# A change to a kernel

A Trainium2 kernel in raw Bass. Each change is traced through the code before it is run; then its result is given, and at the end why.

## The inputs

From the reference program:

~~~python
D_MODEL = 1024
BATCH = 1
SEQ = 512
DEPTH = 1
PLE_DIM = 256
D_FF = 2816
MLA_HEADS = 8
MLA_NOPE = 64
MLA_ROPE = 32
MLA_QK = MLA_NOPE + MLA_ROPE
MLA_V = 64
MLA_Q_RANK = 256
MLA_KV_RANK = 128
ROPE_THETA = 10000.0
DIFF_HEADS = 4
DIFF_QK = 64
DIFF_V = 2 * DIFF_QK
MIX_WIDTH = MLA_HEADS * MLA_V + DIFF_HEADS * DIFF_V
IN_SIZES = (MLA_Q_RANK, MLA_KV_RANK, MLA_ROPE,
            DIFF_HEADS * 2 * DIFF_QK, DIFF_HEADS * 2 * DIFF_QK, DIFF_HEADS * DIFF_V)
N_IN = sum(IN_SIZES)
IN_OFFSETS = [int(v) for v in np.cumsum(IN_SIZES)[:-1]]
Q_BLOCK = 128
EPS = 1e-6
CHUNK = 64
N_META = 16
HEAD_DIM = 64
ROPE_DIM = HEAD_DIM // 4
ROPE_THETA_2 = 500000.0
SB_HEADS = 8
DSA_HEADS = 8
KV_LATENT = 128
NOPE_DIM = HEAD_DIM - ROPE_DIM
IDX_HEADS = 8
IDX_DIM = 64
TOPK_MAX = 256
N_GROUPS = 4
EXP_PER_GROUP = 8
N_EXPERTS = N_GROUPS * EXP_PER_GROUP
TOP_E = 2
D_EXPERT = 512
EXPERT_BLOCK = 128
NORM_EPS = 1e-6
SB_W = SB_HEADS * HEAD_DIM
DSA_W = DSA_HEADS * HEAD_DIM
def setup_inputs(seed=0):
    out = dict(first_inputs(seed))
    for name, value in second_inputs(seed + 1).items():
        if name != "x":
            out[name + "_2"] = value
    return out
def setup_inputs(seed=0):
    import zlib
    import numpy as np
    out = dict(_drawn_inputs(seed))
    spreads = {}
    factors = {'g_ffn1': 2.9,
     'g_q_lat': 8.0,
     'g_kv_lat': 4.904,
     'g_mla_q': 8.0,
     'g_mla_k': 7.337,
     'g_diff_q': 3.609,
     'g_diff_k': 3.032,
     'g_diff_sub': 3.057,
     'g_ffn2': 3.96,
     'g_ple_in': 6.951,
     'b_ple_gate': 6.067,
     'g_ple_out': 3.373,
     'norm_mix_g_2': 3.454,
     'b_group_2': 48.168,
     'b_router_2': 41.064,
     'norm_final_g_2': 8.1,
     'norm_ffn_g_2': 8.0}
    for name, (base, spread) in spreads.items():
        noise = np.random.default_rng([zlib.crc32(name.encode()), seed]).standard_normal(out[name].shape)
        drawn = base * np.exp(spread * noise) if base else spread * noise
        out[name] = __import__('jax').numpy.asarray(drawn.astype(out[name].dtype))
    for name, factor in factors.items():
        out[name] = (out[name] * factor).astype(out[name].dtype)
    return out
~~~

## The kernel

This version passes the check below. Parts that the changes do not touch are left out, as marked.

~~~python
from contextlib import ExitStack
import numpy as np
import concourse.bass as bass
from concourse import mybir
from concourse.bass import ds
F32 = mybir.dt.float32
I32 = mybir.dt.int32
U32 = mybir.dt.uint32
ALU = mybir.AluOpType
ACT = mybir.ActivationFunctionType
AX = mybir.AxisListType.X
P = 128
D = 1024
PLE_STAGE = 9
KD = D // P
S1 = 512
META = 16
S2 = S1 + META
# ... lines 19 to 24 stand in the diff
HEAD_SCALE = 64 ** -0.5
LAMBDA_INIT = 0.2
TOPK = 128
# ... lines 28 to 32 left out
class Geometry:
    def __init__(self, tokens, cuts):
        self.T, self.cuts, self.n = tokens, cuts, tokens // cuts
    def psum(self, PS, bank, lo=0, hi=P):
        if self.cuts == 1:
            return PS[lo:hi, bank, 0:self.n]
        return PS[lo:hi, bank:bank + 2, 0:self.n]
    def row(self, ap):
        if self.cuts == 1:
            return ap
        return ap.rearrange("p (c n) -> p c n", c=2)
    def matmul(self, nc, PS, bank, lhsT, rhs, start, stop, lo=0, m=P):
        for c in range(self.cuts):
            last = nc.tensor.matmul(PS[lo:lo + m, bank + c, 0:self.n], lhsT,
                                    rhs[:, c * self.n:(c + 1) * self.n], start=start, stop=stop)
        return last
G1 = Geometry(S1, 1)
G2 = Geometry(S2, 2)
# ... lines 51 to 53 left out
    def after(self, k=1):
        self.n += k
        return self.n
class Ring:
# ... lines 58 to 68 left out
    def loop_over(self, count, dmas=1):
        for s in range(2):
            self.loads[s] += 16 * dmas * count
# ... lines 72 to 78 stand in the diff
         ("router_bias", 36), ("lambda_q1", 64), ("lambda_k1", 64), ("lambda_q2", 64), ("lambda_k2", 64))
def gain_columns(inputs):
    def columns(a, times=1):
# ... lines 82 to 88 left out
    bias = np.concatenate([np.asarray(inputs["b_group_2"])[0], np.asarray(inputs["b_router_2"])[0]])
    got["router_bias"] = np.tile(bias[None], (P, 1))
    for n, _ in GAINS[-4:]:
        got[n] = np.tile(np.asarray(inputs[n]).reshape(1, 64), (P, 1))
    return np.concatenate([got[n] for n, _ in GAINS], axis=1)
def constants():
# ... lines 95 to 126 left out
    u = np.arange(896) - 384
    c["c_dist"] = np.abs(p[:, None] - u[None, :]).astype(f)
    c["c_slope"] = np.tile(-(2.0 ** (-8.0 * np.arange(1, 5) / 4)).astype(f)[None], (P, 1))
    t = np.arange(640)
# ... lines 131 to 136 stand in the diff
    c["c_g4"] = np.tile((4 - np.arange(4)).astype(f)[None], (P, 1))
    c["c_g8"] = np.tile((8 - np.arange(8)).astype(f)[None], (P, 1))
    e = np.arange(EXPERTS)
    c["c_pair0"] = np.tile((e % BASE).astype(f)[None], (P, 1))
# ... lines 141 to 144 left out
def program(nc, I, out, dbg=None, stop=99):
    ctx = ExitStack()
    with ctx:
        HT0, XN0, WS0, CONST0 = 0, 4224, 8448, 14592
        WORK0, WORDS = 16512, 53200
        M = ctx.enter_context(nc.sbuf_tensor("M", [P, WORDS], F32))
        PS = ctx.enter_context(nc.psum_tensor("PS", [P, 8, 512], F32))
        def at(off, *shape, rows=(0, P), dt=None):
            size = int(np.prod(shape))
            assert off + size <= WORDS, (off, size)
            ap = M[rows[0]:rows[1], off:off + size]
            if dt is not None:
                ap = ap.bitcast(dt)
            if len(shape) == 2:
                return ap.rearrange("p (a b) -> p a b", b=shape[1])
            if len(shape) == 3:
                return ap.rearrange("p (a b c) -> p a b c", b=shape[1], c=shape[2])
            return ap
        hT = at(HT0, KD, S2)
        h1 = hT[:, :, META:S2]
        xnT = at(XN0, KD, S2)
# ... lines 166 to 173 left out
        C = {n: const(w) for n, w in SHAPE_CONSTS}
# ... lines 175 to 177 left out
        ident = C["ident"]
# ... lines 179 to 189 left out
        def stage(eng, name):
            n = stage_no[name] = stage_no.get(name, 0) + 1
            eng.drain().then_inc(stage_done, 1)
            eng.wait_ge(stage_done, WORKERS * n)
# ... lines 194 to 197 left out
        def sems(*names):
            return [sem(n) for n in names]
        small_tiles = sem("small_tiles")
        def before_small(pe, w):
            if w < P:
                pe.sem_inc(small_tiles, 1)
# ... lines 204 to 206 left out
        credits = [(w_used[0], 1), (w_used[1], 1), (tp_free, 2), (ffh_ready, 2), (acc_free, 2)]
# ... lines 208 to 211 left out
        def after(e, s, k=1):
# ... lines 213 to 231 left out
        def norm_dve(dve, G, src, gain, dest=None, signal=True):
# ... lines 233 to 425 left out
        def job_pe(pe, jobs, n, end_chunk=None):
# ... lines 427 to 491 left out
        def v_act(act, dest, n=S1):
# ... lines 493 to 602 left out
            def scores(i, k, j):
                if j == 0:
                    pe.wait_ge(head_in, i * 2 + (k + 1))
                if isinstance(i, int) and i == 0 and k == 0 and j < 2:
                    pass
                else:
                    pe.wait_ge(p_ready, i * 8 + (4 * k + j))
                nc.tensor.matmul(PS[:, j % 2, :], Qs[0:96, k, j * P:(j + 1) * P], KT[0:96, ds(i * 2 + k, 1), :]
                                 if not isinstance(i, int) else KT[0:96, 2 * i + k, :],
                                 start=True, stop=True).then_inc(s_ready, 1)
# ... lines 613 to 680 left out
            def scores(i, k, j):
                if j == 0:
                    pe.wait_ge(d_in, i * 2 + (k + 1))
                if isinstance(i, int) and i == 0 and k == 0 and j < 2:
                    pass
                else:
                    pe.wait_ge(d_b, i * 16 + (2 * (4 * k + j - 1) + 1))
                for m in range(2):
                    rows = slice(64 * m, 64 * m + 64)
                    nc.tensor.matmul(PS[:, 2 * (j % 2) + m, :], Qs[rows, k, j * P:(j + 1) * P], Ks[rows, k, :],
                                     start=True, stop=True).then_inc(d_s, 1)
            def body(i, final):
                for k in range(2):
                    for j in range(4):
                        if j < 3:
                            scores(i, k, j + 1)
                        pe.wait_ge(d_pn, i * 8 + (4 * k + j + 1))
                        pe.wait_ge(d_copied, i * 8 + (4 * k + j + 1))
                        for t in range(4):
                            last = nc.tensor.transpose(PS[:, 4 + j % 2, t * P:(t + 1) * P],
                                                       P1[:, j % 2, t * P:(t + 1) * P], ident)
                        last.then_inc(d_pt, 1)
                        if j == 3 and not (final and k == 1):
                            scores(i if k == 0 else i + 1, 1 - k, 0)
                    pe.wait_ge(d_ofree, i * 2 + (k + 1))
                    pe.wait_ge(d_copied, i * 8 + (4 * k + 6))
                    for t in range(4):
                        last = nc.tensor.matmul(PS[:, 6, :], Vs[:, k, t * P:(t + 1) * P],
                                                PT[:, k, t * S1:(t + 1) * S1], start=t == 0, stop=t == 3)
                    last.then_inc(d_done, 1)
# ... lines 711 to 919 left out
        QB, KB = at(WORK0 + 7840, 4, S2), at(WORK0 + 9952, 4, S2)
        VB = at(WORK0 + 12064, 5, S1)
        QI, KI = at(WORK0 + 14624, 4, S2), at(WORK0 + 16736, S2)
        CKV, KR = at(WORK0 + 17264, S2), at(WORK0 + 17792, S2)
        WI = at(WORK0 + 18320, 5, 8)
        MB = at(WORK0 + 18400, 5, S2)
        YA, YB = at(WORK0 + 21040, 4, S2), at(WORK0 + 23152, 4, S2)
        cidk = at(WORK0 + 25264, S2)
        SCR = WORK0 + 25792
        R1, R2, R3 = at(SCR, 2, S2), at(SCR + 1056, 2, S2), at(SCR + 2112, 2, S2)
        KIW, KRW, CKVW = at(SCR + 3168, KD, P), at(SCR + 4192, KD, P), at(SCR + 5216, KD, P)
        WIW, WUK, WUV = at(SCR + 6240, KD, 8), at(SCR + 6304, 4 * P), at(SCR + 6816, S1)
# ... lines 932 to 936 left out
        c_out, r_x, r_rot, r_out, v2_ready, v2_free = sems("c_out", "r_x", "r_rot", "r_out", "v2_ready", "v2_free")
        ck_ready, ck_out = sems("ck_ready", "ck_out", )
# ... lines 939 to 943 left out
        def proj2_sp(sp):
# ... lines 945 to 965 left out
            for c in range(2):
                s, ready, use = ring.chunk()
# ... lines 968 to 973 stand in the diff
            with pe.Fori(0, 4) as i:
# ... lines 975 to 1007 left out
            for c in range(2):
                s, ready, use = ring.chunk()
                pe.wait_ge(w_ready[s], ready)
                for t, (lo, w) in enumerate(TOK_TILES):
                    k = after("pe", v2_free)
                    pe.wait_ge(v2_free, k)
                    for a in range(KD):
                        last = nc.tensor.matmul(PS[0:w, 2 + (k - 1) % 2, 0:256], xnT[:, a, lo:lo + w],
# ... lines 1016 to 1033 stand in the diff
                pe.wait_ge(b_free, pair + 1)
                G2.matmul(nc, PS, 4 + 2 * (pair % 2), WUK[:, pair * P:(pair + 1) * P], CKV, True, True).then_inc(b_ready, 1)
        def proj2_act(act):
            ring = rings["act"]
            with act.Fori(0, 4) as i:
                for k in range(2):
                    s, ready, use = ring.looped(i, k)
                    act.wait_ge(w_used[s], use + 1)
                    nc.scalar.activation(G2.row((KA if k else QA)[:, ds(i, 1), :].rearrange("p a n -> p (a n)")),
                                         G2.psum(PS, 2 * k), ACT.Copy,
                                         scale=1.0 if k else HEAD_SCALE).then_inc(c_out, 1)
            ring.loop_over(4)
            with act.Fori(0, 4) as i:
                for k in range(2):
                    s, ready, use = ring.looped(i, k)
                    act.wait_ge(w_used[s], use + 1)
                    nc.scalar.activation(G2.row(R1[:, k, :]), G2.psum(PS, 2 * k), ACT.Copy).then_inc(r_x, 1)
            ring.loop_over(4)
            for k in range(2):
                act.wait_ge(ck_ready, k + 1)
                nc.scalar.activation(G2.row(R1[:, k, :]), G2.psum(PS, 2 * k), ACT.Copy).then_inc(r_x, 1)
            act.wait_ge(ck_ready, 3)
# ... lines 1056 to 1063 stand in the diff
                nc.scalar.activation(dest, PS[0:w, 2 + (k - 1) % 2, 0:n], ACT.Copy).then_inc(v2_free, 1)
        def rope2_dve(dve, k, wait, dest):
            dve.wait_ge(r_rot, wait)
            nc.vector.tensor_tensor(G2.row(R2[:, k, :]), G2.psum(PS, 4 + 2 * k), G2.row(sin2), ALU.mult)
            nc.vector.tensor_tensor(R3[:, k, :], R1[:, k, :], cos2, ALU.mult)
            dve.drain()
            nc.vector.tensor_tensor(dest, R2[:, k, :] if len(dest.shape) == 2 else R2[:, k:k + 1, :],
                                    R3[:, k, :] if len(dest.shape) == 2 else R3[:, k:k + 1, :],
                                    ALU.add).then_inc(r_out, 1)
        def proj2_dve(dve):
# ... lines 1074 to 1080 left out
            for k, dest in enumerate((KR, KI)):
                rope2_dve(dve, k, 8 + k + 1, dest)
            ring.chunk(), ring.chunk()
            dve.drain()
            for pair in range(4):
# ... lines 1086 to 1091 stand in the diff
        nones = at(SCR + 7504, P)
        t_in, t_done, t_z, t_ln, t_sp, t_zc, t_a, t_ofree = sems("t_in", "t_done", "t_z", "t_ln", "t_sp",
                                                                      "t_zc", "t_a", "t_ofree")
        credits += [(t_done, 1), (t_ofree, 1)]
        ORDER = (4, 3, 2, 1, 0)
        STEPS = [(k, kt) for k in range(2) for kt in ORDER]
        def spans(kt, lo=None):
# ... lines 1099 to 1108 left out
        def stick_pe(pe):
# ... lines 1110 to 1119 left out
            with pe.Fori(0, 4) as i:
                pe.wait_ge(t_in, i + 1)
                z(i, 0)
                for s, (k, kt) in enumerate(STEPS):
# ... lines 1124 to 1127 left out
                    bank = 2 * (s % 2)
# ... lines 1129 to 1154 left out
        def stick_pool(pool):
            with pool.Fori(0, 4) as i:
                pool.wait_ge(t_done, i * 2 + 1)
                nc.gpsimd.tensor_copy(Qp.rearrange("p (a n) -> p a n", a=1), QA[:, ds(i, 1), :])
                nc.gpsimd.tensor_copy(Kp.rearrange("p (a n) -> p a n", a=1), KA[:, ds(i, 1), :])
                nc.gpsimd.tensor_copy(Vp[:, 0:4, :], VA[:, 0:4, ds(i * P, P)])
                nc.gpsimd.tensor_copy(Vp[0:16, 4:5, :], VA[0:16, 4:5, ds(i * P, P)])
                pool.drain().then_inc(t_in, 1)
# ... lines 1163 to 1192 left out
        def stick_dve(dve):
            nc.vector.memset(nones, -1.0)
            dve.drain()
            with dve.Fori(0, 4) as i:
                for s, (k, kt) in enumerate(STEPS):
# ... lines 1198 to 1214 left out
                    elif kt == 3:
                        nc.vector.tensor_copy(SS[:, 0, lo:S2], SPT[:, s % 2, lo:S2])
                        dve.drain()
                        nc.vector.tensor_tensor(SS[0:16, 0, 512:528], SS[0:16, 0, 512:528], SS[0:16, 1, 512:528], ALU.add)
                    elif kt > 0:
                        new, old = (kt + 1) % 2, kt % 2
                        nc.vector.tensor_copy(SS[:, new, lo:lo + P], SPT[:, s % 2, lo:lo + P])
# ... lines 1222 to 1385 stand in the diff
        credits += [(m_sig, 2), (m_t, 4)]
# ... lines 1387 to 1456 left out
        def out_act(act):
            for n, (t, lo, w, half) in enumerate(HN_JOBS):
                act.wait_ge(hn_ready, n + 1)
                nc.scalar.activation(HN[0:w, t, 512 * half:512 * half + 512], PS[0:w, n % 2, :], ACT.Copy).then_inc(hn_free, 1)
# ... lines 1461 to 1465 left out
        def mix2_pool(pool):
# ... lines 1467 to 1495 stand in the diff
        RG0 = WS0
        XT_, HH, HTT = at(RG0, D), at(RG0 + 2048, S1), at(RG0 + 3072, S1)
        SG2, GROW = at(RG0 + 4096, S1), at(RG0 + 5120, D)
        XG, YO = at(HT0, D), at(HT0 + 2048, D)
# ... lines 1500 to 1532 left out
        rw_in, ss_set, rs5, un_ready, u_stored = sems("rw_in", "ss_set", "rs5", "un_ready", "u_stored")
        ut_ready, ut_out, lg_ready = sems("ut_ready", "ut_out", "lg_ready", )
        ge_in, ge_out, ex_in, ex_out = sems("ge_in", "ge_out", "ex_in", "ex_out")
        e_onehot, e_counted, slots_ready, buf_ready = sems("e_onehot", "e_counted", "slots_ready", "buf_ready")
        w1_in, w3_in, w2_in = ([sem(f"{n}{k}") for k in range(2)] for n in ("w1_in", "w3_in", "w2_in"))
        g_in, y_st = sems("g_in", "y_st")
        x_tp, x_cp, h_one, h_done, h_silu, h_mul, h_tp, h_cp, y_done, y_cp = sems(
            "x_tp", "x_cp", "h_one", "h_done", "h_silu", "h_mul", "h_tp", "h_cp", "y_done", "y_cp")
        comb_in, frs, fout = [sem(f"comb_in{t}") for t in range(5)], sem("frs"), sem("fout")
# ... lines 1542 to 1551 stand in the diff
            pool.drain()
            for c in range(2):
                lo = (BASE + 8 * c) * P
                pool.dma_start(y_dram[lo:lo + 8 * P, :].rearrange("(c p) d -> p c d", p=P),
                               ZERO.unsqueeze(1).to_broadcast([P, 8, D])).then_inc(y_zeroed, 16)
# ... lines 1557 to 1596 left out
                    nc.tensor.matmul(PS[:, 0, 32 * t:32 * t + 32], C["before"] if b == t else ones, ES[:, b, :],
                                     start=b == 0, stop=b == t)
# ... lines 1599 to 1723 left out
        def experts_sp(sp):
# ... lines 1725 to 1745 left out
            with sp.Fori(0, last) as i:
                pair(i + (BASE - 1), [sp.value_load(EBI[0:1, k, ds(i, 1)], min_val=0, max_val=EXPERTS - 1)
# ... lines 1748 to 1754 stand in the diff
                nc.gpsimd.tensor_copy(IDX, BT[:, b:b + 1] if isinstance(b, int) else BT[:, ds(b, 1)])
                pool.drain()
                nc.gpsimd.indirect_dma_start(
                    out=XG, out_offset=None, in_=u_dram,
                    in_offset=bass.IndirectOffsetOnAxis(ap=IDX.bitcast(U32), axis=0)).then_inc(g_in, 16)
# ... lines 1760 to 1764 left out
        def experts_pe(pe):
            def transpose_rows(gathered):
# ... lines 1767 to 1773 stand in the diff
                    last = nc.tensor.matmul(PS[ROWS * k:ROWS * k + ROWS, bank, :],
# ... lines 1775 to 1789 left out
                last.then_inc(h_done, 1)
# ... lines 1791 to 1797 stand in the diff
                for k in range(2):
# ... lines 1799 to 1825 left out
        def experts_dve(dve):
# ... lines 1827 to 1833 left out
            def turned(i):
                dve.wait_ge(h_tp, i + 1)
                nc.vector.tensor_copy(HTT, PS[:, 4, :]).then_inc(h_cp, 1)
# ... lines 1837 to 1981 left out
    I = {n: nc.dram_tensor(n, a.shape, F32, kind="ExternalInput").ap() for n, a in arrays.items()}
# ... lines 1983 to 1999 left out
~~~

## The check

Each version is built for the chip and then run in the instruction-level simulator with its race detector on. The run must end, and the outputs must be finite and agree with the reference within bounds. A version can fail by a data race, a semaphore race, a deadlock, NaN or inf, wrong values, a read of memory that it has not written, or a refusal by the build. The simulator fills memory that was never written with NaN and refuses most reads of bytes that still belong to an earlier tile.

## Change 1, to the kernel above

~~~diff
--- before.py
+++ after.py
@@ -19,6 +19,8 @@
 FF = 2816
 FT = FF // P
 TOK_TILES = [(0, 128), (128, 128), (256, 128), (384, 128), (512, 16)]
+TAIL0 = S2 - 32
+KEYS = (144, 272, 400, S2, S2)
 EPS = 1e-6
 BIG = 1e30
 MLA_SCALE = 96 ** -0.5
@@ -72,7 +74,7 @@
             self.uses[s] += count
 SHAPE_CONSTS = (("ident", P), ("tri", P), ("before", P), ("strict", P), ("negdiag", P), ("bd64", P), ("bd32", P),
                 ("rot32", P), ("rot64", P), ("iota", P), ("slope", 4), ("cidq", 5), ("tokid", 5), ("valid", 5),
-                ("g4", 4), ("g8", 8), ("pair0", 32), ("half0", 32))
+                ("g4", 4), ("g8", 8), ("pair0", 32), ("half0", 32), ("bd16", 8))
 GAINS = (("g_ffn1", 8), ("g_mix", 8), ("g_ffn2", 8), ("g_ple_in", 8), ("b_ple_gate", 8), ("g_ple_out", 8),
          ("norm_mix_g_2", 8), ("g_q_lat", 2), ("g_kv_lat", 1), ("g_diff_sub", 1), ("g_diff_q", 1), ("g_diff_k", 1),
          ("mla_q_nope", 1), ("mla_q_rope", 1), ("mla_k_nope", 1), ("mla_k_rope", 1),
@@ -131,6 +133,8 @@
     cid = np.where(t < META, 0, 1 + (t - META) // 64).astype(f)
     c["c_cidk"] = np.tile(cid[None, :S2], (P, 1))
     c["c_cidq"] = cid.reshape(5, P).T.copy()
+    c["c_cidq"][:, 4] = cid[TAIL0 + p % 32]
+    c["c_bd16"] = (p[:, None] // 16 == np.arange(8)[None, :]).astype(f)
     c["c_tokid"] = (t.reshape(5, P).T - S2).astype(f).copy()
     c["c_valid"] = (t.reshape(5, P).T < S2).astype(f).copy()
     c["c_iota"] = np.tile(np.arange(P, dtype=f)[None], (P, 1))
@@ -968,6 +972,20 @@
                 sp.wait_ge(w_used[s], use)
                 sp.dma_start(slot(s, 0, KD, 256), w2cols(OFF["va"] + 256 * c, 256)).then_inc(w_ready[s], 16)
         SMALL_IN = 16 * 11
+        VBD, CKM = at(SCR + 9300, S1), at(SCR + 9172, P)
+        QTAIL = at(SCR + 8660, 4, P)
+        V_TILES = [(CKV[:, META + P * t:META + P * t + P], P) for t in range(4)]
+        V_TILES += [(CKV[:, 0:META], META), (CKM, P)]
+        V2_JOBS = 10 + 5 + len(V_TILES)
+        tails_set, = sems("tails_set")
+        def proj2_pool(pool):
+            pool.wait_ge(ck_out, 1)
+            nc.gpsimd.tensor_copy(CKM.rearrange("p (h m) -> p h m", h=8), over(CKV[:, 0:META], 8)).then_inc(tails_set, 1)
+            pool.wait_ge(r_out, 12)
+            for i in range(4):
+                nc.gpsimd.tensor_copy(QTAIL[:, i, :].rearrange("p (m r) -> p m r", m=4), over(QI[:, i, TAIL0:S2], 4))
+        def over(ap, a):
+            return ap.unsqueeze(1).to_broadcast([ap.shape[0], a, ap.shape[1]])
         def proj2_pe(pe):
             ring = rings["pe"]
             pe.wait_ge(xn_ready, after("pe", xn_ready, KD))
@@ -1016,18 +1034,20 @@
                                                 slot(s, 0, KD, 256)[:, a, :], start=a == 0, stop=a == KD - 1)
                     last.then_inc(v2_ready, 1)
                 pe.drain().then_inc(w_used[s], 1)
-            for t, (lo, w) in enumerate(TOK_TILES):
+            for t in range(5):
                 k = after("pe", v2_free)
                 pe.wait_ge(v2_free, k)
-                for a in range(KD):
-                    last = nc.tensor.matmul(PS[0:w, 2 + (k - 1) % 2, 0:8], xnT[:, a, lo:lo + w], WIW[:, a, :],
-                                            start=a == 0, stop=a == KD - 1)
+                for m in range(4 if t == 4 else 1):
+                    to, lo, w = (slice(32 * m, 32 * m + 32), TAIL0, 32) if t == 4 else (slice(0, P), t * P, P)
+                    for a in range(KD):
+                        last = nc.tensor.matmul(PS[to, 2 + (k - 1) % 2, 0:8], xnT[:, a, lo:lo + w], WIW[:, a, :],
+                                                start=a == 0, stop=a == KD - 1)
                 last.then_inc(v2_ready, 1)
-            pe.wait_ge(ck_out, 1)
-            for t, (lo, w) in enumerate(TOK_TILES):
+            pe.wait_ge(tails_set, 1)
+            for lhsT, w in V_TILES:
                 k = after("pe", v2_free)
                 pe.wait_ge(v2_free, k)
-                nc.tensor.matmul(PS[0:w, 2 + (k - 1) % 2, :], CKV[:, lo:lo + w], WUV, start=True,
+                nc.tensor.matmul(PS[0:w, 2 + (k - 1) % 2, :], lhsT, WUV, start=True,
                                  stop=True).then_inc(v2_ready, 1)
             pe.wait_ge(r_out, 12)
             for pair in range(4):
@@ -1056,8 +1076,8 @@
             nc.scalar.activation(G2.row(CKV), G2.psum(PS, 0), ACT.Copy).then_inc(ck_out, 1)
             ring.chunk(), ring.chunk()
             jobs = [(w, VA[0:w, t, 256 * c:256 * c + 256], 256) for c in range(2) for t, (lo, w) in enumerate(TOK_TILES)]
-            jobs += [(w, WI[0:w, t, :], 8) for t, (lo, w) in enumerate(TOK_TILES)]
-            jobs += [(w, VB[0:w, t, :], S1) for t, (lo, w) in enumerate(TOK_TILES)]
+            jobs += [(P, WI[:, t, :], 8) for t in range(5)]
+            jobs += [(w, (VB[0:w, t, :] if t < 5 else VBD), S1) for t, (lhsT, w) in enumerate(V_TILES)]
             for w, dest, n in jobs:
                 k = after("act", v2_ready)
                 act.wait_ge(v2_ready, k)
@@ -1086,6 +1106,11 @@
                 dve.wait_ge(b_ready, pair + 1)
                 nc.vector.tensor_tensor(G2.row(KB[:, pair, :]), G2.psum(PS, 4 + 2 * (pair % 2)), G2.row(KR),
                                         ALU.add).then_inc(b_free, 1)
+            dve.wait_ge(v2_free, 2 + V2_JOBS)
+            by_head = VBD.rearrange("p (h d) -> p h d", h=8)
+            nc.vector.tensor_tensor(by_head, by_head, bc(C["bd16"], 64), ALU.mult)
+        def bc(ap, n):
+            return ap.unsqueeze(len(ap.shape)).to_broadcast(list(ap.shape) + [n])
         Qp, Kp, Vp = at(SCR, S2), at(SCR + 528, S2), at(SCR + 1056, 5, P)
         EX, SPT, SS = at(SCR + 1696, 2, S2), at(SCR + 2752, 2, S2), at(SCR + 3808, 2, S2)
         AT = at(SCR + 4864, 5, S2)
@@ -1222,164 +1247,242 @@
                         nc.vector.tensor_tensor(SS[:, new, lo + P:S2], SS[:, old, lo + P:S2], SPT[:, s % 2, lo + P:S2],
                                                 ALU.add)
                     dve.drain()
-        Qj, WIj = at(SCR, 4, P), at(SCR + 512, 16)
-        RL, SC, WK = at(SCR + 528, 2, S2), at(SCR + 1584, S2), at(SCR + 2112, S2)
-        NB, M8 = at(SCR + 2640, S2), at(SCR + 3168, 8)
-        x_in, x_free, x_s, x_r, x_acc = sems("x_in", "x_free", "x_s", "x_r", "x_acc")
-        credits += [(x_free, 1), (x_r, 2), (x_acc, 2)]
-        def index_pool(pool, j, w):
-            pool.wait_ge(x_free, j + 1)
-            if isinstance(j, int):
-                nc.gpsimd.tensor_copy(Qj[:, :, 0:w], QI[:, :, j * P:j * P + w])
-                nc.gpsimd.tensor_copy(WIj[0:w, 0:8], WI[0:w, j, :])
-                nc.gpsimd.tensor_copy(WIj[0:w, 8:9], C["cidq"][0:w, j:j + 1])
-            else:
-                nc.gpsimd.tensor_copy(Qj, QI[:, :, ds(j * P, P)])
-                nc.gpsimd.tensor_copy(WIj[:, 0:8].rearrange("p (a n) -> p a n", a=1), WI[:, ds(j, 1), :])
-                nc.gpsimd.tensor_copy(WIj[:, 8:9], C["cidq"][:, ds(j, 1)])
-            pool.drain().then_inc(x_in, 1)
-        def index_pe(pe, j, w):
-            pe.wait_ge(x_in, j + 1)
-            for h in range(8):
+        RL, SC, WK = at(SCR, 4, S2), at(SCR + 2112, S2), at(SCR + 2640, S2)
+        NB, M8 = at(SCR + 3168, 2, S2), at(SCR + 4224, 8)
+        x_s, x_r, x_acc = sems("x_s", "x_r", "x_acc")
+        X_UNITS = [(j, h) for j in range(5) for h in range(8)]
+        def key_chunks(n):
+            return [(0, n)] if n <= 512 else [(0, n // 2), (n // 2, n // 2)]
+        def by_chunk(ap, n):
+            return ap if n <= 512 else ap.rearrange("p (c n) -> p c n", c=2)
+        def chunk_banks(bank, n):
+            return PS[:, bank, 0:n] if n <= 512 else PS[:, bank:bank + 2, 0:n // 2]
+        def index_pe(pe):
+            for n, (j, h) in enumerate(X_UNITS):
                 rows = slice(64 * (h % 2), 64 * (h % 2) + 64)
-                pe.wait_ge(x_r, j * 8 + (h + 1))
-                before_small(pe, w)
-                for c in range(2):
-                    last = nc.tensor.matmul(PS[0:w, 2 * (h % 2) + c, 0:264], Qj[rows, h // 2, 0:w],
-                                            KI[rows, 264 * c:264 * c + 264], start=True, stop=True)
+                if n >= 4:
+                    pe.wait_ge(x_r, n - 3)
+                q = QI[rows, h // 2, j * P:(j + 1) * P] if j < 4 else QTAIL[rows, h // 2, :]
+                for c, (lo, w) in enumerate(key_chunks(KEYS[j])):
+                    last = nc.tensor.matmul(PS[:, 2 * (n % 4) + c, 0:w], q,
+                                            KI[rows, lo:lo + w], start=True, stop=True)
                 last.then_inc(x_s, 1)
-        def index_act(act, j, w):
-            for h in range(8):
-                act.wait_ge(x_s, j * 8 + (h + 1))
-                act.wait_ge(x_acc, j * 8 + (h + 1))
-                nc.scalar.activation(G2.row(RL[0:w, h % 2, :]), G2.psum(PS, 2 * (h % 2), 0, w), ACT.Relu).then_inc(x_r, 1)
-        def index_dve(dve, j, w):
-            dve.wait_ge(x_in, j + 1)
-            nc.vector.tensor_scalar(NB[0:w], cidk[0:w], WIj[0:w, 8:9], -BIG, ALU.is_gt, ALU.mult)
-            for h in range(8):
-                dve.wait_ge(x_r, j * 8 + (h + 3))
+        def index_act(act):
+            for n, (j, h) in enumerate(X_UNITS):
+                act.wait_ge(x_s, n + 1)
+                if n >= 4:
+                    act.wait_ge(x_acc, n - 3)
+                nc.scalar.activation(by_chunk(RL[:, n % 4, 0:KEYS[j]], KEYS[j]), chunk_banks(2 * (n % 4), KEYS[j]),
+                                     ACT.Relu).then_inc(x_r, 1)
+        def index_dve(dve):
+            for n, (j, h) in enumerate(X_UNITS):
+                keys = KEYS[j]
+                sc, wk, nb = SC[:, 0:keys], WK[:, 0:keys], NB[:, j % 2, 0:keys]
                 if h == 0:
-                    nc.vector.tensor_scalar(SC[0:w], RL[0:w, 0, :], WIj[0:w, 0:1], None, ALU.mult).then_inc(x_acc, 1)
+                    nc.vector.tensor_scalar(nb, cidk[:, 0:keys], C["cidq"][:, j:j + 1], -BIG, ALU.is_gt, ALU.mult)
+                    dve.drain()
+                dve.wait_ge(x_r, n + 1)
+                nc.vector.scalar_tensor_tensor(sc, RL[:, n % 4, 0:keys], WI[:, j, h:h + 1], nb if h == 0 else sc,
+                                               ALU.mult, ALU.add).then_inc(x_acc, 1)
+                dve.drain()
+                if h < 7:
+                    continue
+                for r in range(TOPK // 8):
+                    src = wk if r else sc
+                    nc.vector.max(M8, src)
+                    dve.drain()
+                    nc.vector.match_replace(out=wk, in_to_replace=M8, in_values=src, imm_value=-3e38)
+                    dve.drain()
+                nc.vector.tensor_tensor(wk, wk, sc, ALU.is_equal)
+                dve.drain()
+                nc.vector.scalar_tensor_tensor(MB[:, j, 0:keys], wk, -BIG, nb, ALU.mult, ALU.add)
+        PX = [at(WORK0 + 1056, 8, S2), at(SCR, 8, S2)]
+        PTX, OS, MT = at(SCR + 4224, 3, S1), at(SCR + 5760, 2, S1), at(SCR + 6784, 2, 2 * P)
+        XMIN, XSUM, RSUM = at(SCR + 7296, 40), at(SCR + 7336, 40), at(SCR + 7376, 40)
+        PM = at(SCR + 7416, 2, P)
+        PSF = PS.rearrange("p b n -> p (b n)")
+        E_UNITS = [(j, h) for j in range(4) for h in range(8)] + [(4, 0), (4, 1)]
+        LAST = len(E_UNITS) - 1
+        e_s, e_x, e_p, e_pt, e_copied, e_av, e_os, e_pm = sems("e_s", "e_x", "e_p", "e_pt", "e_copied", "e_av",
+                                                                        "e_os", "e_pm")
+        def main_bank(n):
+            return n % 4 if n < 24 else 1 + 2 * (n % 2)
+        def bank_before(n):
+            return n - 4 if n < 24 else (21, 23)[n - 24] if n < 26 else n - 2
+        def turn_slots():
+            order = []
+            for n, (j, h) in enumerate(E_UNITS):
+                order.append(("p", n))
+                if h == 1 and j > 0:
+                    order.append(("o", j - 1))
+                if h == 7 or n == LAST:
+                    order.append(("m", j))
+            order.append(("o", 4))
+            return {what: k for k, what in enumerate(order)}
+        SLOT = turn_slots()
+        def slot_bank(k):
+            return 4 + k % 2
+        def unit_keys(n):
+            j = E_UNITS[n][0]
+            return min(j + 1, 4)
+        def unit_scores(n):
+            lo, w = main_bank(n) * 512, META + P * unit_keys(n)
+            if w > 512:
+                lo -= META
+            return PSF[:, lo:lo + w]
+        def unit_rows(n):
+            j, h = E_UNITS[n]
+            return PX[j % 2][:, h, 0:META + P * unit_keys(n)]
+        def dsa_pe(pe):
+            def scores(n):
+                j, h = E_UNITS[n]
+                bank, main = main_bank(n), P * unit_keys(n)
+                if bank_before(n) >= 0:
+                    pe.wait_ge(e_x, bank_before(n) + 1)
+                if j < 4:
+                    rows = slice(64 * (h % 2), 64 * (h % 2) + 64)
+                    q, k = QB[rows, h // 2, j * P:(j + 1) * P], KB[rows, h // 2, :]
+                    if j < 3:
+                        nc.tensor.matmul(PS[:, bank, 0:META + main], q, k[:, 0:META + main], start=True,
+                                         stop=True).then_inc(e_s, 1)
+                        return
+                    nc.tensor.matmul(PS[:, bank - 1, 512 - META:512], q, k[:, 0:META], start=True, stop=True)
+                    nc.tensor.matmul(PS[:, bank, 0:main], q, k[:, META:S2], start=True, stop=True).then_inc(e_s, 1)
+                    return
+                for m in range(4):
+                    rows, to = slice(64 * h, 64 * h + 64), slice(32 * m, 32 * m + 32)
+                    q, k = QB[rows, m, TAIL0:S2], KB[rows, m, :]
+                    nc.tensor.matmul(PS[to, bank - 1, 512 - META:512], q, k[:, 0:META], start=True, stop=True)
+                    last = nc.tensor.matmul(PS[to, bank, 0:main], q, k[:, META:S2], start=True, stop=True)
+                last.then_inc(e_s, 1)
+            def slot_free(k):
+                if k >= 2:
+                    pe.wait_ge(e_copied, k - 1)
+                return slot_bank(k)
+            def turn(n):
+                j, h = E_UNITS[n]
+                bank = slot_free(SLOT["p", n])
+                pe.wait_ge(e_p, n + 1)
+                for t in range(unit_keys(n)):
+                    lo = META + P * t
+                    last = nc.tensor.transpose(PS[:, bank, t * P:(t + 1) * P], PX[j % 2][:, h, lo:lo + P], ident)
+                last.then_inc(e_pt, 1)
+            def turn_meta(j):
+                bank = slot_free(SLOT["m", j])
+                if j < 4:
+                    pe.wait_ge(e_pm, j + 1)
+                    last = nc.tensor.transpose(PS[:, bank, 0:P], PM[:, j % 2, :], ident)
                 else:
-                    nc.vector.scalar_tensor_tensor(SC[0:w], RL[0:w, h % 2, :], WIj[0:w, h:h + 1], SC[0:w], ALU.mult,
-                                                   ALU.add).then_inc(x_acc, 1)
+                    for u in range(2):
+                        last = nc.tensor.transpose(PS[0:META, bank, u * P:(u + 1) * P], PX[0][:, u, 0:META], ident)
+                last.then_inc(e_pt, 1)
+            def turn_out(j):
+                bank = slot_free(SLOT["o", j])
+                pe.wait_ge(e_os, j + 1)
+                for i in range(4 if j < 4 else 1):
+                    last = nc.tensor.transpose(PS[:, bank, i * P:(i + 1) * P], OS[:, j % 2, i * P:(i + 1) * P], ident)
+                last.then_inc(e_pt, 1)
+            def values(n):
+                j, h = E_UNITS[n]
+                out, tiles = 6 + j % 2, unit_keys(n)
+                if h == 0 and j >= 2:
+                    pe.wait_ge(e_os, j - 1)
+                pe.wait_ge(e_copied, SLOT["p", n] + 1)
+                pt = PTX[:, n % 3, :]
+                if j < 4:
+                    for t in range(tiles):
+                        last = nc.tensor.matmul(PS[:, out, h * 64:h * 64 + 64], pt[:, t * P:(t + 1) * P],
+                                                VB[:, t, h * 64:h * 64 + 64], start=h == 0 and t == 0, stop=False,
+                                                skip_group_check=True)
+                    return
+                for t in range(tiles):
+                    for m in range(4):
+                        v = VB[:, t, m * P + h * 64:m * P + h * 64 + 64]
+                        nc.tensor.matmul(PS[32 * m:32 * m + 32, out, h * 64:h * 64 + 64],
+                                         pt[:, t * P + 32 * m:t * P + 32 * m + 32], v, start=h == 0 and t == 0, stop=False,
+                                         skip_group_check=True)
+            def values_meta(j):
+                out = 6 + j % 2
+                pe.wait_ge(e_copied, SLOT["m", j] + 1)
+                if j < 4:
+                    nc.tensor.matmul(PS[:, out, :], MT[:, j % 2, 0:P], VBD, start=False, stop=True,
+                                     skip_group_check=True).then_inc(e_av, 1)
+                    return
+                for u in range(2):
+                    for m in range(4):
+                        v = VB[0:META, 4, m * P + u * 64:m * P + u * 64 + 64]
+                        last = nc.tensor.matmul(PS[32 * m:32 * m + 32, out, u * 64:u * 64 + 64],
+                                                MT[0:META, 0, u * P + 32 * m:u * P + 32 * m + 32], v,
+                                                start=False, stop=True, skip_group_check=True)
+                last.then_inc(e_av, 1)
+            for n in range(3):
+                scores(n)
+            for n, (j, h) in enumerate(E_UNITS):
+                turn(n)
+                if n + 3 <= LAST:
+                    scores(n + 3)
+                if h == 1 and j > 0:
+                    turn_out(j - 1)
+                if h > 0:
+                    values(n - 1)
+                if h == 7 or n == LAST:
+                    turn_meta(j)
+                    values(n)
+                    values_meta(j)
+            turn_out(4)
+        def dsa_pool(pool):
+            for j in range(4):
+                pool.wait_ge(e_p, 8 * j + 8)
+                if j >= 2:
+                    pool.wait_ge(e_pt, SLOT["m", j - 2] + 1)
+                nc.gpsimd.tensor_copy(PM[:, j % 2, :].rearrange("p (h m) -> p h m", h=8),
+                                      PX[j % 2][:, :, 0:META]).then_inc(e_pm, 1)
+        def dsa_act(act):
+            for n in range(LAST + 1):
+                act.wait_ge(e_x, n + 1)
+                nc.scalar.activation(unit_rows(n), unit_rows(n), ACT.Exp, bias=XMIN[:, n:n + 1], scale=-1.0,
+                                     accum_out=XSUM[:, n:n + 1]).then_inc(e_p, 1)
+        def dsa_dve(dve):
+            def masked(n):
+                j = E_UNITS[n][0]
+                dve.wait_ge(e_s, n + 1)
+                nc.vector.tensor_tensor_reduce(unit_rows(n), unit_scores(n), MB[:, j, 0:META + P * unit_keys(n)],
+                                               -HEAD_SCALE, 3e38, ALU.add, ALU.min,
+                                               accum_out=XMIN[:, n:n + 1]).then_inc(e_x, 1)
+            def turned(what, dest, source):
+                dve.wait_ge(e_pt, SLOT[what] + 1)
+                nc.vector.tensor_copy(dest, source).then_inc(e_copied, 1)
+            def out_rows(j):
+                n0, heads = (8 * j, 8) if j < 4 else (32, 2)
+                dve.wait_ge(e_p, n0 + heads)
+                nc.vector.reciprocal(RSUM[:, n0:n0 + heads], XSUM[:, n0:n0 + heads])
                 dve.drain()
-            nc.vector.tensor_tensor(SC[0:w], SC[0:w], NB[0:w], ALU.add)
-            dve.drain()
-            for r in range(TOPK // 8):
-                src = WK if r else SC
-                nc.vector.max(M8[0:w], src[0:w])
-                dve.drain()
-                nc.vector.match_replace(out=WK[0:w], in_to_replace=M8[0:w], in_values=src[0:w], imm_value=-3e38)
-                dve.drain()
-            nc.vector.tensor_tensor(WK[0:w], WK[0:w], SC[0:w], ALU.is_equal)
-            dve.drain()
-            dest = MB[0:w, j, :] if isinstance(j, int) else MB[:, ds(j, 1), :]
-            wk, nb = (WK[0:w], NB[0:w]) if isinstance(j, int) else (
-                WK.rearrange("p (a n) -> p a n", a=1), NB.rearrange("p (a n) -> p a n", a=1))
-            nc.vector.scalar_tensor_tensor(dest, wk, -BIG, nb, ALU.mult, ALU.add)
-            dve.drain().then_inc(x_free, 1)
-        def every_index_tile(eng, tile):
-            with eng.Fori(0, 4) as j:
-                tile(eng, j, P)
-            tile(eng, 4, 16)
-        Qh, Vh = at(SCR, 2, S2), at(SCR + 1056, 2, 320)
-        SX, PX = at(SCR + 1696, 2, S2), at(SCR + 2752, 2, S2)
-        PTX = at(SCR + 3808, 2, 5 * S2)
-        st2 = at(SCR + 9088, 32)
-        e_in, e_done, e_s, e_b, e_nm, e_p, e_pn, e_pt, e_copied, e_ofree = sems(
-            "e_in", "e_done", "e_s", "e_b", "e_nm", "e_p", "e_pn", "e_pt", "e_copied", "e_ofree")
-        credits += [(e_done, 2), (e_copied, 1), (e_ofree, 1), (e_b, 1)]
-        def dsa_steps():
-            return [(k, j, 5 * k + j) + TOK_TILES[j] for k in range(2) for j in range(5)]
-        def dsa_pe(pe):
-            def scores(i, s):
-                k, j, _, lo, w = dsa_steps()[s]
-                if j == 0:
-                    pe.wait_ge(e_in, i * 2 + (k + 1))
-                if not (isinstance(i, int) and s < 2):
-                    pe.wait_ge(e_b, i * 10 + s)
-                before_small(pe, w)
-                for c in range(2):
-                    rhs = Kh[0:64, k, 264 * c:264 * c + 264]
-                    last = nc.tensor.matmul(PS[0:w, 2 * (s % 2) + c, 0:264], Qh[0:64, k, lo:lo + w], rhs,
-                                            start=True, stop=True)
-                last.then_inc(e_s, 1)
-            def body(i, final):
-                for k, j, s, lo, w in dsa_steps():
-                    if j < 4:
-                        scores(i, s + 1)
-                    pe.wait_ge(e_pn, i * 10 + (s + 1))
-                    pe.wait_ge(e_copied, i * 10 + (s + 1))
-                    before_small(pe, w)
-                    for t, (tl, tw) in enumerate(TOK_TILES):
-                        last = nc.tensor.transpose(PS[0:tw, 4 + t // 4, (t % 4) * P:(t % 4) * P + w],
-                                                   PX[0:w, s % 2, tl:tl + tw], ident[0:w, 0:w])
-                    last.then_inc(e_pt, 1)
-                    if j == 4:
-                        if not (final and k == 1):
-                            scores(i if k == 0 else i + 1, 5 * (1 - k))
-                        if k == 0:
-                            pe.wait_ge(e_ofree, i + 1)
-                        pe.wait_ge(e_copied, i * 10 + (s + 2))
-                        for t, (tl, tw) in enumerate(TOK_TILES):
-                            for c in range(2):
-                                last = nc.tensor.matmul(PS[64 * k:64 * k + 64, 6 + c, 0:264],
-                                                        Vh[0:tw, k, t * 64:t * 64 + 64],
-                                                        PTX[0:tw, k, t * S2 + 264 * c:t * S2 + 264 * c + 264],
-                                                        start=t == 0, stop=t == 4)
-                        last.then_inc(e_done, 1)
-            scores(0, 0)
-            with pe.Fori(0, 3) as i:
-                body(i, False)
-            body(3, True)
-        Kh = at(WORK0 + 1056, 2, S2)
-        def dsa_pool(pool):
-            with pool.Fori(0, 4) as i:
-                for k in range(2):
-                    rows = slice(64 * k, 64 * k + 64)
-                    pool.wait_ge(e_done, i * 2 + (k + 1))
-                    nc.gpsimd.tensor_copy(Qh[0:64, k:k + 1, :], QB[rows, ds(i, 1), :])
-                    pool.drain()
-                    nc.gpsimd.tensor_copy(Kh[0:64, k:k + 1, :], KB[rows, ds(i, 1), :])
-                    pool.drain()
-                    v = Vh[:, k, :].rearrange("p (t d) -> p t d", t=5)
-                    nc.gpsimd.tensor_copy(v[:, 0:4, :], VB[:, 0:4, ds(i * 128 + k * 64, 64)])
-                    nc.gpsimd.tensor_copy(v[0:16, 4:5, :], VB[0:16, 4:5, ds(i * 128 + k * 64, 64)])
-                    pool.drain().then_inc(e_in, 1)
-        def dsa_act(act):
-            with act.Fori(0, 4) as i:
-                for k, j, s, lo, w in dsa_steps():
-                    b = s % 2
-                    act.wait_ge(e_nm, i * 10 + (s + 1))
-                    nc.scalar.activation(PX[0:w, b, :], SX[0:w, b, :], ACT.Exp, bias=st2[0:w, b:b + 1],
-                                         accum_out=st2[0:w, 4 + b:5 + b]).then_inc(e_p, 1)
-                    act.wait_ge(e_pt, i * 10 + (s + 1))
-                    pt = PTX[:, k, :].rearrange("p (t q) -> p t q", t=5)
-                    nc.scalar.activation(pt[:, 0:4, lo:lo + w],
-                                         PS[:, 4, :].rearrange("p (t q) -> p t q", t=4)[:, :, 0:w], ACT.Copy)
-                    nc.scalar.activation(pt[0:16, 4, lo:lo + w], PS[0:16, 5, 0:w], ACT.Copy)
-                    act.drain().then_inc(e_copied, 1)
-                act.wait_ge(e_done, i * 2 + 4)
-                nc.scalar.activation(G2.row(YB[:, ds(i, 1), :].rearrange("p a n -> p (a n)")), G2.psum(PS, 6),
-                                     ACT.Copy).then_inc(e_ofree, 1)
-        def dsa_dve(dve):
-            with dve.Fori(0, 4) as i:
-                for k, j, s, lo, w in dsa_steps():
-                    b = s % 2
-                    dve.wait_ge(e_s, i * 10 + (s + 1))
-                    nc.vector.scalar_tensor_tensor(G2.row(SX[0:w, b, :]), G2.psum(PS, 2 * b, 0, w), HEAD_SCALE,
-                                                   G2.row(MB[0:w, j, :]), ALU.mult, ALU.add).then_inc(e_b, 1)
-                    dve.drain()
-                    nc.vector.reduce_max(st2[0:w, 2 + b:3 + b], SX[0:w, b, :], axis=AX)
-                    dve.drain()
-                    nc.vector.tensor_scalar(st2[0:w, b:b + 1], st2[0:w, 2 + b:3 + b], -1.0, None, ALU.mult
-                                            ).then_inc(e_nm, 1)
-                    dve.wait_ge(e_p, i * 10 + (s + 1))
-                    nc.vector.reciprocal(st2[0:w, 6 + b:7 + b], st2[0:w, 4 + b:5 + b])
-                    dve.drain()
-                    nc.vector.tensor_scalar(PX[0:w, b, :], PX[0:w, b, :], st2[0:w, 6 + b:7 + b], None,
-                                            ALU.mult).then_inc(e_pn, 1)
+                dve.wait_ge(e_av, j + 1)
+                nc.vector.tensor_tensor(OS[:, j % 2, 0:heads * 64].rearrange("p (h d) -> p h d", h=heads),
+                                        PS[:, 6 + j % 2, 0:heads * 64].rearrange("p (h d) -> p h d", h=heads),
+                                        bc(RSUM[:, n0:n0 + heads], 64), ALU.mult).then_inc(e_os, 1)
+            masked(0)
+            masked(1)
+            for n, (j, h) in enumerate(E_UNITS):
+                if n + 2 <= LAST:
+                    masked(n + 2)
+                w, bank = P * unit_keys(n), slot_bank(SLOT["p", n])
+                turned(("p", n), PTX[:, n % 3, 0:w], PS[:, bank, 0:w])
+                if h == 0 and j > 0:
+                    out_rows(j - 1)
+                if h == 1 and j > 0:
+                    bank = slot_bank(SLOT["o", j - 1])
+                    turned(("o", j - 1), YB[:, :, (j - 1) * P:j * P], PS[:, bank, :].rearrange("p (i q) -> p i q", i=4))
+                if h == 7:
+                    bank = slot_bank(SLOT["m", j])
+                    turned(("m", j), MT[:, j % 2, 0:P], PS[:, bank, 0:P])
+                if n == LAST:
+                    bank = slot_bank(SLOT["m", 4])
+                    turned(("m", 4), MT[0:META, 0, :], PS[0:META, bank, 0:2 * P])
+            out_rows(4)
+            bank = slot_bank(SLOT["o", 4])
+            turned(("o", 4), YB[:, :, S1:S2],
+                   PS[:, bank, 0:P].rearrange("p (m r) -> p m r", m=4)[:, :, META:2 * META])
         GS = at(SCR, 4, S2)
         GT = at(SCR + 2112, 4, S2)
         m_gate, m_up, m_sig, m_t = sems("m_gate", "m_up", "m_sig", "m_t")
@@ -1467,29 +1570,29 @@
             for t in (KRW, WUK):
                 nc.gpsimd.memset(t, 0.0)
             pool.drain().then_inc(zeroed, 1)
+            proj2_pool(pool); stage(pool, "pool")
+            stick_pool(pool); stage(pool, "pool")
             stage(pool, "pool")
-            stick_pool(pool); stage(pool, "pool")
-            every_index_tile(pool, index_pool); stage(pool, "pool")
             dsa_pool(pool); stage(pool, "pool")
             stage(pool, "pool"); stage(pool, "pool")
         def mix2_pe(pe):
             norm_pe(pe, G2); proj2_pe(pe); stage(pe, "pe")
             stick_pe(pe); stage(pe, "pe")
-            every_index_tile(pe, index_pe); stage(pe, "pe")
+            index_pe(pe); stage(pe, "pe")
             dsa_pe(pe); stage(pe, "pe")
             gates_pe(pe); stage(pe, "pe")
             out_pe(pe); stage(pe, "pe")
         def mix2_act(act):
             norm_act(act, G2, hT); proj2_act(act); stage(act, "act")
             stick_act(act); stage(act, "act")
-            every_index_tile(act, index_act); stage(act, "act")
+            index_act(act); stage(act, "act")
             dsa_act(act); stage(act, "act")
             gates_act(act); stage(act, "act")
             out_act(act); stage(act, "act")
         def mix2_dve(dve):
             norm_dve(dve, G2, hT, g["norm_mix_g_2"]); proj2_dve(dve); stage(dve, "dve")
             stick_dve(dve); stage(dve, "dve")
-            every_index_tile(dve, index_dve); stage(dve, "dve")
+            index_dve(dve); stage(dve, "dve")
             dsa_dve(dve); stage(dve, "dve")
             gates_dve(dve); stage(dve, "dve")
             stage(dve, "dve")
@@ -1542,10 +1645,6 @@
         gfin_in, rows_stored, y_zeroed = sems("gfin_in", "rows_stored", "y_zeroed")
         hsum = sem("hsum")
         credits += [(ut_out, 2)]
-        def bc(ap, n):
-            return ap.unsqueeze(2).to_broadcast([ap.shape[0], ap.shape[1], n])
-        def over(ap, a):
-            return ap.unsqueeze(1).to_broadcast([ap.shape[0], a, ap.shape[1]])
         ZERO = at(WORK0 + 12800, D)
         def zero_rows_pool(pool):
             nc.gpsimd.memset(ZERO, 0.0)
@@ -1748,7 +1847,7 @@
                                       for k in range(2)])
         def expert(name, e, tiles):
             w = I[name][e:e + 1] if isinstance(e, int) else I[name][ds(e, 1)]
-            return w.rearrange("o (a p) n -> p (o a) n", p=P)
+            return w.rearrange("o (p a) n -> p (o a) n", p=P)
         credits += [(x_tp, 1), (h_mul, 1), (y_cp, 1), (y_st, 1)]
         def experts_pool(pool):
             def gather(b):
@@ -1767,7 +1866,7 @@
                 pe.wait_ge(g_in, gathered)
                 for a in range(KD):
                     last = nc.tensor.transpose(PS[:, a // 4, (a % 4) * P:(a % 4) * P + P],
-                                               XG[:, a * P:(a + 1) * P], ident)
+                                               XG.rearrange("t (p c) -> t c p", c=KD)[:, a, :], ident)
                 last.then_inc(x_tp, 1)
             def both(bank, wide, weights, a, start, stop):
                 for k in range(2):
@@ -1791,7 +1890,8 @@
             def w2(i):
                 pe.wait_ge(h_mul, i + 2)
                 for a in range(4):
-                    last = nc.tensor.transpose(PS[:, 4, a * P:(a + 1) * P], HH[:, a * P:(a + 1) * P], ident)
+                    last = nc.tensor.transpose(PS[:, 4, a * P:(a + 1) * P],
+                                               HH.rearrange("t (p c) -> t c p", c=4)[:, a, :], ident)
                 last.then_inc(h_tp, 1)
                 pe.wait_ge(h_cp, i + 1)
                 pe.wait_ge(y_cp, i + 1)
~~~

### Trace

1. Hunks in order.
- Globals `TAIL0 = 496` and `KEYS = (144, 272, 400, 528, 528)`.
- Constant `bd16` (8 columns), and column 4 of `cidq` redefined.
- Scratch `VBD`, `CKM`, `QTAIL`; semaphore `tails_set`; new `proj2_pool`.
- `proj2_pe`, `proj2_act`, `proj2_dve`: `WI` tile 4 becomes four copies of 32 rows, and V tiles are shifted by META, with two META tiles.
- Index stage rewritten without loops: `RL`, `SC`, `WK`, `NB`, `M8`, PSUM banks 0-7, semaphores `x_s`, `x_r`, `x_acc`.
- DSA stage rewritten: `PX`, `PTX`, `OS`, `MT`, `PM`, eight `e_*` semaphores, banks 0-3 scores, 4-5 turns, 6-7 outputs.
- `mix2_*` calls; `bc` and `over` moved.
- Experts: weight rows as `(p a)`, strided transposes of `XG` and `HH`.

2. Space. SCR = 16512 + 25792 = 42304, and `WORDS` leaves 10896 words there. `QTAIL` is 8660..9172, `CKM` 9172..9300, `VBD` 9300..9812. Printed proj2 buffers end at 7328 and stick's `nones` at 7632. Index ends at 4232. DSA: `PX[1]` to 4224, `PTX` to 5760, `OS` to 6784, `MT` to 7296, three 40-word vectors to 7416, `PM` to 7672. No overlap among printed buffers; lines 932-936 are left out. `PX[0]` covers WORK0+1056..5280. Old `Kh` already stood at its start. The allocations of `QA` and `KA` are left out, but the gap up to `QB` at 7840 equals 1056+2112+2112+2560, which fits `QA`, `KA`, `VA`, all dead after stick.

3. Constants. Shape constants total 1375, then 1383; gains 358. Their sum 1741 is below 1920. `cid` has 640 entries and `TAIL0 + p % 32` peaks at 527. The definition of `p` is left out; it must be an integer array.

4. Does `KEYS` cut a visible key? Query 127 has cid 2, so keys below 144 are visible. Query 255 has cid 4, giving 272; query 383 gives 400; query 511 gives 528. Exact.

5. Proj2 Pool. `ck_out` reaches 1 after ACT writes `CKV`; Pool fills `CKM` and increments `tails_set`, on which PE waits. `r_out` 12 is PE's own threshold for all rotations, so `QI` is complete before `QTAIL` is copied. The later stage drain publishes `QTAIL`.

6. V2 counts. Jobs are 10 + 5 + 6 = 21 on both PE and ACT. The wait of `k` on two alternating banks implies a credit of 2 (its line is left out). DVE waits for 23, the last `VBD` copy, before multiplying. `VBD` row 16h+m holds V of META key m, and `bd16` keeps head h only. `WI` tile 4 writes four quadrants with `a == 0` clearing each quadrant; all 128 rows are written before ACT reads.

7. Stage counts. Pool had six `stage` calls and still has six; the others also keep six. Barriers agree.

8. Index. Unit 0 writes bank 0, unit 3 bank 6, and unit 4 waits `x_r` 1, unit 0's read. ACT unit 4 waits `x_acc` 1 before rewriting `RL` slot 0. Unit 39 waits 36, unit 35. At 528 keys, two 264-column chunks fill banks 2s and 2s+1, matching `chunk_banks`. Even and odd heads use different row tiles, but each bank sees one parity only. DVE drains between each dependent pair; `nb` added first gives either -1e30 or the true sum. Tail queries use `QTAIL` row 32m+r, token 496+r, consistent with `WI` and `cidq`.

9. DSA score banks. Units 0..23 use `n % 4`. Unit 24 writes bank 0 columns 496..511 and bank 1; prior users are 20 and 21, and the wait is `e_x` 22. Unit 25 takes banks 2 and 3 and waits 24. Unit 26 waits 25, unit 33 waits 32. DVE reads from `512 - 16` for 528 words, exactly those. Tail head is 2m+h in quadrant m, in the scores and in the V slices alike.

10. Could the turn slots deadlock? Order is p0..p7, m0, p8, p9, o0, and at the end p32, p33, o3, m4, o4. PE and DVE issue the same order. PE slot k waits `e_copied` k-1, the copy of k-2. PE at n issues `scores(n + 3)`, needing `masked(n + 1)` (or an earlier one), which DVE issues in trip n-1, after trip n-2's copies, all issued by PE by trip n-2. At n = 9, `turn_out(0)` needs `e_os` 1 from DVE trip 8, which needs `e_av` 1 from PE trip 7. At n = 33 the same holds for tile 3. No cycle.

11. Reuse. `PTX` slot 0 is rewritten at p3 after `e_pt` for turn 3; `values(0)` was issued in PE trip 1. Closed, since the Trainium skill's TensorE page says matmuls complete in program order. `masked(16)` rewrites `PX[0]` after DVE took m0, which follows `e_pm` 1, so Pool has read it. `masked(32)` likewise follows m2. `PM` slot 0 for j = 2 waits `e_pt` of m0. Bank 6 for j = 2 waits `e_os` 1.

12. Accumulation. One `start` at h 0, t 0 clears the bank's bits; head 1 then overwrites its clear columns, and `VBD` adds to all 512. Tile 4 clears per quadrant. This agrees with the Trainium skill's PSUM page. Every column DVE reads has been written.

13. Values. Reduction gives min of -0.125(s + mask), so `Exp` with scale -1 and that bias is exp(s - max); the mask gives zero. The argument order of `tensor_tensor_reduce` has no printed confirmation. Division by the sum happens in `out_rows` after `e_p` and a drain. Tail output columns META..2*META of each 32 are tokens 512..527, as `YB[:, :, S1:S2]` needs.

14. Dropped `before_small`: its aim is not visible; proj2's printed 16-row matmuls ran without it. The quadrant starts 0/32/64/96 of the 32-row slices are legal, and GpSimd touches SBUF only.

15. Experts. Weight chunk a, partition p is row 8p+a; transposed `XG` chunk a gives column 8p+a. For w2, four chunks give 4p+a on both sides. Loads through `expert` lie in omitted lines.

16. `bc` on a 2-D operand unsqueezes axis 2 as before, and both helpers exist before any call.

17. Weighing: no fault followed to an end. Residual risk lies in hidden scratch and the removed `before_small`. The riskiest new access is the rewrite of `PX[0]` by `masked(16)`, closed by `turned(("m", j), ...)` behind `pe.wait_ge(e_pm, j + 1)`. The forecast is a pass.

Verdict before the run: it passes the check (chance of passing: 80 in 100).

### Result

The version passed the check. It also gave the right result on a Trainium2 chip.

## Why change 1 passed

A near version failed with a data race:

~~~text
PsumBankConflict: PSUM bank conflict (core 0): PE WRITE(PS) and the earlier PE WRITE(PS) both use PSUM bank 1, partitions 0-31, and nothing orders them: the earlier instruction is PE instruction #2589 and engine PE is only synchronized with PE instructions through #2587. PSUM collision: two Tensor Engine matmuls from different row tiles (stationary operands at SBUF partitions 0 and 64, tiling mode 64x128) write the same PSUM bank quadrant (partitions 0-127 and 0-127) without ordering. The PE array runs different row tiles of one tiling mode concurrently; on trn2 this is NRT error 1004 (PSUM_COLLISION) at 4 or more fp32 columns per matmul and silently wrong sums at 1-2 columns.
[cut]
~~~

From that version to this one:

~~~diff
--- before.py
+++ after.py
@@ -1307,7 +1307,7 @@
                                                                         "e_os", "e_pm")
         def main_bank(n):
-            return 1 + n % 3 if n < 24 else 1 + 2 * (n % 2)
+            return n % 4 if n < 24 else 1 + 2 * (n % 2)
         def bank_before(n):
-            return n - 3 if n < 24 else (22, 23)[n - 24] if n < 26 else n - 2
+            return n - 4 if n < 24 else (21, 23)[n - 24] if n < 26 else n - 2
         def turn_slots():
             order = []
@@ -1327,6 +1327,8 @@
             return min(j + 1, 4)
         def unit_scores(n):
-            w = META + P * unit_keys(n)
-            return PSF[:, main_bank(n) * 512 - META:main_bank(n) * 512 - META + w]
+            lo, w = main_bank(n) * 512, META + P * unit_keys(n)
+            if w > 512:
+                lo -= META
+            return PSF[:, lo:lo + w]
         def unit_rows(n):
             j, h = E_UNITS[n]
@@ -1341,7 +1343,10 @@
                     rows = slice(64 * (h % 2), 64 * (h % 2) + 64)
                     q, k = QB[rows, h // 2, j * P:(j + 1) * P], KB[rows, h // 2, :]
+                    if j < 3:
+                        nc.tensor.matmul(PS[:, bank, 0:META + main], q, k[:, 0:META + main], start=True,
+                                         stop=True).then_inc(e_s, 1)
+                        return
                     nc.tensor.matmul(PS[:, bank - 1, 512 - META:512], q, k[:, 0:META], start=True, stop=True)
-                    nc.tensor.matmul(PS[:, bank, 0:main], q, k[:, META:META + main], start=True,
-                                     stop=True).then_inc(e_s, 1)
+                    nc.tensor.matmul(PS[:, bank, 0:main], q, k[:, META:S2], start=True, stop=True).then_inc(e_s, 1)
                     return
                 for m in range(4):
@@ -1388,5 +1393,5 @@
                     for t in range(tiles):
                         last = nc.tensor.matmul(PS[:, out, h * 64:h * 64 + 64], pt[:, t * P:(t + 1) * P],
-                                                VB[:, t, h * 64:h * 64 + 64], start=t == 0, stop=False,
+                                                VB[:, t, h * 64:h * 64 + 64], start=h == 0 and t == 0, stop=False,
                                                 skip_group_check=True)
                     return
@@ -1395,5 +1400,5 @@
                         v = VB[:, t, m * P + h * 64:m * P + h * 64 + 64]
                         nc.tensor.matmul(PS[32 * m:32 * m + 32, out, h * 64:h * 64 + 64],
-                                         pt[:, t * P + 32 * m:t * P + 32 * m + 32], v, start=t == 0, stop=False,
+                                         pt[:, t * P + 32 * m:t * P + 32 * m + 32], v, start=h == 0 and t == 0, stop=False,
                                          skip_group_check=True)
             def values_meta(j):
~~~

The easiest place to break was score-bank sharing between heads. Even heads read SBUF rows 0-63 and odd heads rows 64-127, so they are different row tiles. The message and the Trainium skill's PSUM page give the rule: different row tiles of one tiling mode must not write one PSUM bank quadrant unordered.

The near version used `1 + n % 3` and always put the META scores in `bank - 1`. Unit 0's main scores went to bank 1. Unit 1's META scores also went to bank 1, at columns 496-511. Both are issued back to back before any `e_x` wait. That is likely the reported pair, with partitions 0 and 64.

Here `n % 4` and the single matmul for `j < 3` keep units 0-23 in one bank each: even heads in 0 and 2, odd heads in 1 and 3. From unit 24, even units own banks 0-1 and odd units 2-3. At the change of parity, `(21, 23)[n - 24]` makes units 24 and 25 wait for `e_x` 22 and 24, which cover units 21 and 23.

The near version had a second fault, which its run stopped before showing (not run). `start=t == 0` per head clears earlier heads' bits, so `values_meta` would overwrite their sums. `h == 0 and t == 0` removes it here.

The trace in hindsight. The forecast was right. Step 9 traced the DSA banks and the waits 22, 24, 25 and 32 correctly, but only as reuse after DVE reads. It never asked which row tile writes each bank, though step 8 asked that for the index stage. The near version's actual race was therefore not closed for DSA. Step 12 did close the near version's second fault, the repeated `start`.

Steps 2, 3, 6 and 15 leaned on left-out lines: buffers, `p`, the credit of 2 and the expert loads. Step 13 left the argument order of `tensor_tensor_reduce` open. The simulator pass and the right chip result settle these for this program, though the chip result does not prove every ordering.

To carry over. When score matmuls from SBUF rows 0-63 and 64-127 are re-banked or split over two PSUM banks, list for every bank which row tile writes it, the spill bank and the change of scheme included. Require a wait or an explicit drain wherever the row tile changes, in one tiling mode, within one bank quadrant.
